# A change to a kernel

A Trainium2 kernel in raw Bass. Each change is traced through the code before it is run; then its result is given, and at the end why.

## The inputs

From the reference program:

~~~python
D_MODEL = 1024
BATCH = 1
SEQ = 512
DEPTH = 2
GRID_W = 64
CTX_LEN = 256
EPS = 1e-6
ADA_CHUNKS = 6
MLA_HEADS = 4
MLA_NOPE = 64
MLA_ROPE = 32
MLA_QK = MLA_NOPE + MLA_ROPE
MLA_V = 64
MLA_Q_LORA = 192
MLA_KV_LORA = 128
ROPE_THETA = 10000.0
Q_BLOCK = 128
GDN_HEADS = 4
GDN_DK = 128
GDN_DV = 128
GDN_CONV = 3
GDN_CHUNK = 64
POOL_WINDOWS = (2, 4, 8, 16)
POOL_GROUP = 64
POOL_WIDTH = POOL_GROUP * len(POOL_WINDOWS)
D_MIX = MLA_HEADS * MLA_V + GDN_HEADS * GDN_DV + POOL_WIDTH
N_EXPERTS = 16
EC_CAPACITY_FACTOR = 2
D_EXPERT = 512
IN_SPLITS = (MLA_Q_LORA, MLA_KV_LORA, MLA_ROPE,
             GDN_HEADS * GDN_DK, GDN_HEADS * GDN_DK, GDN_HEADS * GDN_DV, GDN_HEADS * GDN_DV,
             2 * GDN_HEADS, 2 * GDN_HEADS, POOL_WIDTH)
IN_COLS = sum(IN_SPLITS)
kernel_name = "hybrid_mla_gdn_pool_ecmoe_dit"
~~~

The reference program's inputs, by name, type and shape:

~~~text
x: float32 [1, 512, 1024]
c: float32 [1, 1024]
ctx: float32 [1, 256, 1024]
c_ctx: float32 [1024]
ada_w: float32 [2, 1024, 6144]
ada_b: float32 [2, 6144]
norm1_g: float32 [2, 1024]
norm2_g: float32 [2, 1024]
w_in: float32 [2, 1024, 2672]
mla_q_a_norm: float32 [2, 192]
mla_w_uq: float32 [2, 192, 384]
mla_kv_a_norm: float32 [2, 128]
mla_w_ukv: float32 [2, 128, 512]
mla_q_norm: float32 [2, 96]
mla_k_norm: float32 [2, 96]
gdn_conv_w: float32 [2, 3, 1536]
gdn_a_log: float32 [2, 2, 4]
gdn_dt_bias: float32 [2, 2, 4]
gdn_norm_g: float32 [2, 128]
pool_w: float32 [2, 4, 64, 64]
pool_scale: float32 [2, 256]
w_out: float32 [2, 1024, 1024]
moe_router: float32 [2, 1024, 16]
moe_w_gate: float32 [2, 16, 1024, 512]
moe_w_up: float32 [2, 16, 1024, 512]
moe_w_down: float32 [2, 16, 512, 1024]
~~~

## The kernel

This version passes the check below. Parts that the changes do not touch are left out, as marked.

~~~python
from contextlib import ExitStack
import numpy as np
import concourse.bass as bass
from concourse import mybir
F32 = mybir.dt.float32
ALU = mybir.AluOpType
ACT = mybir.ActivationFunctionType
AX = mybir.AxisListType
P = 128
D = 1024
KD = D // P
CTX = 256
SEQ = 512
T = CTX + SEQ
NT = T // P
CT = CTX // P
# ... lines 17 to 20 left out
H = 4
NOPE, ROPE, DV = 64, 32, 64
QK = NOPE + ROPE
Q_LORA, KV_LORA = 192, 128
GH = 4
# ... lines 26 to 28 left out
N_EXP = 16
F_EXP = 512
FK = F_EXP // P
CAP_L = 2 * SEQ // N_EXP
CAP_C = 2 * CTX // N_EXP
CAP = CAP_L + CAP_C
PAIRS = N_EXP // 2
# ... lines 36 to 49 left out
SEGS = ((0, CTX), (CTX, SEQ))
COL_ADA, COL_N1, COL_N2, COL_CONV, COL_KV, COL_GN, COL_Q, COL_PS = 0, 48, 56, 64, 100, 101, 102, 104
N_COLS = 106
# ... lines 53 to 88 left out
def build_program(nc, A, out):
    ctx = ExitStack()
    with ctx:
        def sb(name, shape):
            return ctx.enter_context(nc.sbuf_tensor(name, shape, F32))
        def sem(name):
            return ctx.enter_context(nc.semaphore(name))
        xT = sb("xT", [P, KD, T])
        hT = sb("hT", [P, KD, T])
# ... lines 98 to 100 left out
        dT = sb("dT", [P, 2, T])
        arena = sb("arena", [P, 12 * T])
        ident = sb("ident", [P, P])
        ones = sb("ones", [P, P])
# ... lines 105 to 109 left out
        pstage = hT[:, 0, 0:P]
        cstage = arena[0:16, 11 * T:11 * T + P]
        cols = sb("cols", [P, N_COLS])
# ... lines 113 to 115 left out
        wuq = sb("wuq", [P, 2, H * QK])
        wukv = sb("wukv", [P, H * (NOPE + DV)])
        poolw = sb("poolw", [P, 2, P])
# ... lines 119 to 121 left out
        eps = sb("eps", [P, 2])
        small = sb("small", [P, 640])
        psum = ctx.enter_context(nc.psum_tensor("psum", [P, BANKS, 512], F32))
        mixT = hT
        mods_of = [modraw[:, l * 6 * KD:(l + 1) * 6 * KD, :] for l in range(DEPTH)]
        amod_of = [amods[:, l, :, :, :] for l in range(DEPTH)]
        def at(t, first, shape):
            n = int(np.prod(shape))
            v = t[:, first:first + n]
            if len(shape) == 2:
                return v.rearrange("p (a b) -> p a b", a=shape[0])
            if len(shape) == 3:
                return v.rearrange("p (a b c) -> p a b c", a=shape[0], b=shape[1])
            if len(shape) == 4:
                return v.rearrange("p (a b c d) -> p a b c d", a=shape[0], b=shape[1], c=shape[2])
            return v
# ... lines 138 to 143 stand in the diff
        BB = at(big, 3 * UW, (UW,))
        rows = at(arena, 10 * T, (2, H, QK))
        rtmp = at(arena, 10 * T + 2 * H * QK, (H, QK))
        rot1 = at(arena, 10 * T + 3 * H * QK, (H, ROPE))
        rot2 = at(arena, 10 * T + 3 * H * QK + H * ROPE, (H, 2, 2, ROPE // 4))
        assert 3 * H * QK + 2 * H * ROPE <= 2 * T
        abrow = arena[0:16, 0:T]
        krow = arena[0:ROPE, 4 * T:5 * T]
# ... lines 152 to 159 left out
        qkvT = at(big, 0, (12, T))
        KT = at(arena, 0, (H, T))
        QT = at(arena, 4 * T, (H, T))
# ... lines 163 to 169 stand in the diff
        gAT = [at(arena, o, (GH, P)) for o in dir_at]
        gML = [at(arena, o + G1, (GH, P)) for o in dir_at]
        gX = [at(arena, o + 2 * G1, (GH, 2, P)) for o in dir_at]
        gD = [at(arena, o + 2 * G1, (GH, P)) for o in dir_at]
        gY = [at(arena, o + 4 * G1, (GH, P)) for o in dir_at]
        gQK = [at(arena, o + 5 * G1, (GH, P)) for o in dir_at]
        gKD = [at(arena, o + 6 * G1, (GH, P)) for o in dir_at]
        gQG = [at(arena, o + 7 * G1, (GH, P)) for o in dir_at]
        S = at(arena, 2 * GW, (2, GH, P))
        szT = at(sz, 0, (4, T))
        szrow = sz[0:2, 0:ADA_FIRST * SLOT_COLS]
        dTrow = dT[0:2, :, :].rearrange("p c t -> p (c t)")
        assert ADA_GROUP * SLOT_COLS <= 2 * T
        hrow = at(big, 0, (NT, D))
# ... lines 184 to 188 left out
        G = [at(arena, t * N_EXP * CAP_L, (N_EXP, CAP_L)) for t in range(SEQ // P)]
        G += [at(arena, (SEQ // P) * N_EXP * CAP_L + t * N_EXP * CAP_C, (N_EXP, CAP_C)) for t in range(CT)]
        at_m = N_EXP * (SEQ // P * CAP_L + CT * CAP_C)
        NW = 1 + N_EXP
        mrow = arena[0:NW, at_m:at_m + N_EXP * CAP]
        tokaff = at(arena, at_m + N_EXP * CAP, (NT, NW))
        affT = at(sz, 0, (T,))
        tkw = at(sz, T, (T,))
        sel = at(sz, 2 * T, (T,))
        csum = at(sz, 3 * T, (T,))
        xs = at(arena, 0, (KD, 2, CAP))
        hid = at(arena, 1536, (2, FK, CAP))
        sg = at(arena, 2304, (2, 2, CAP))
        ylat = at(arena, 2688, (D,))
        yctx = at(arena, 2688 + D, (D,))
# ... lines 204 to 214 left out
        rden = small[:, 416:420]
        gt4 = small[:, 420:436].rearrange("p (d w h) -> p d w h", d=2, w=2)
        aff = small[:, 436:532].rearrange("p (i e) -> p i e", i=NT)
# ... lines 218 to 224 left out
        idx = ctx.enter_context(nc.sbuf_tensor("idx", [P, 2, PAIRS], mybir.dt.uint32))
        hD = [nc.dram_tensor("h_rows_%s" % n, (SEGS[g][1], D), F32).ap() for g, n in enumerate(("ctx", "lat"))]
# ... lines 227 to 232 left out
        s_xin = sem("s_xin")
        s_out = sem("s_out")
        s_outrow = sem("s_outrow")
# ... lines 236 to 242 stand in the diff
        where = {}
        uses = [0] * BANKS
        turn = [0]
# ... lines 246 to 248 left out
        def product_ready(eng, key, i=None):
            b, n, per = where[key]
            eng.wait_ge(bank_full[b], plus(n + 1, per, i))
            return psum[:, b, :]
        def read_out(ins, key):
            ins.then_inc(bank_free[where[key][0]], 1)
        def evacuated(eng, key, i=None):
            b, n, per = where[key]
            eng.wait_ge(bank_free[b], plus(n + 1, per, i))
        def attended(eng, l, calls, n):
            i, h = calls[n]
            if h == H - 1:
# ... lines 261 to 266 stand in the diff
            return (n // 4, n % 4) if n < 8 else ((n - 8) // 2, 4 + n % 2)
        def ada_keys(group):
            return [("ar",) + x for x in ADA_LATER[group * ADA_GROUP:(group + 1) * ADA_GROUP]]
        assert ADA_GROUPS == NT + 1
        def channel_parameters(eng, l):
            for dst, src in (
# ... lines 273 to 280 left out
                    (pstage[COL_PS:COL_PS + 2, :], A["pool_scale"][l].rearrange("(r p) -> r p", p=P))):
# ... lines 282 to 284 left out
        def _(pe):
            held = []
            def claim(key):
                while turn[0] % BANKS in held:
                    turn[0] += 1
                b = turn[0] % BANKS
                turn[0] += 1
                if uses[b]:
                    pe.wait_ge(bank_free[b], uses[b])
                where[key] = (b, uses[b], 0)
                uses[b] += 1
                return psum[:, b, :]
            def done(ins, key):
                ins.then_inc(bank_full[where[key][0]], 1)
            def last_use(ins, key=None):
                if key is None:
                    freed[0] += 1
                    ins.then_inc(slot_used, 1)
                    freed_by.append(freed[0])
                else:
                    freed_by.append((key, None))
            def weights(name):
                n = len(loads)
                loads.append(name)
                pe.wait_ge(slot_full[n % SLOTS], 16 * (n // SLOTS + 1))
                return ring[:, n % SLOTS, :].rearrange("p (k c) -> p k c", k=KD)
# ... lines 311 to 365 left out
            for l in range(DEPTH):
                s = sems[l]
                need_ctx = l < DEPTH - 1
                tiles = range(NT) if need_ctx else range(CT, NT)
# ... lines 370 to 383 left out
                def chunk(key, w, c0, c1, which):
                    bs = [(g, claim(key + (g,))) for g in which]
                    for k in range(KD):
                        if key[2] == "pool0":
                            pe.wait_ge(s["h1"], k + 1)
                        for g, b in bs:
                            t0, n = SEGS[g]
                            m = pe.matmul(b[0:c1 - c0, 0:n], lhsT=w[:, k, c0:c1], rhs=hT[:, k, t0:t0 + n],
                                          start=k == 0, stop=k == KD - 1)
                            if k == KD - 1:
                                done(m, key + (g,))
# ... lines 395 to 435 left out
                jobs = [("k", i) for i in range(NT)] + [("q", i) for i in tiles]
                pe.wait_ge(s["par"], 16 * PAR_DMAS)
                def project(n):
                    kind, i = jobs[n]
                    t = slice(i * P, (i + 1) * P)
                    key = (kind, l, i)
                    b = claim(key)
                    if kind == "k":
                        m = pe.matmul(b[:, 0:512], lhsT=KVG[:, t], rhs=wukv[:, :], start=True, stop=True)
                    else:
                        pe.matmul(b[:, 0:H * QK], lhsT=QG0[:, t], rhs=wuq[:, 0, :], start=True, stop=False)
                        m = pe.matmul(b[:, 0:H * QK], lhsT=QG1[0:64, t], rhs=wuq[0:64, 1, :], start=False, stop=True)
                    done(m, key)
                def turn_rows(n):
                    kind, i = jobs[n]
                    key = (kind + "t", l, i)
                    b = claim(key)
                    pe.wait_ge(s["row2"], n + 1)
                    for h in range(H):
                        m = pe.transpose(b[0:QK, h * P:(h + 1) * P], rows[:, n % 2, h, :], ident[:, :])
                    done(m, key)
                def qkv(m):
                    if m % 2 == 0:
                        qkv_w[0] = weights(("in", l, 4 + m // 2))
                    chunk(("in", l, "qkv%d" % m), qkv_w[0], m % 2 * P, (m % 2 + 1) * P, (0, 1))
                    if m % 2:
                        last_use(None, ("in", l, "qkv%d" % m, 1))
# ... lines 463 to 465 left out
                for n in range(len(jobs)):
                    if n + 2 < len(jobs):
                        project(n + 2)
                    turn_rows(n)
                    if n % 2:
# ... lines 471 to 489 stand in the diff
                def scores(i, h):
                    k0 = 0
                    for part, nk in enumerate(keys_of(i)):
                        key = ("s", l, i, h, part)
                        b = claim(key)
                        done(pe.matmul(b[:, 0:nk * P], lhsT=QT[0:QK, h, i * P:(i + 1) * P],
                                       rhs=KT[0:QK, h, k0:k0 + nk * P], start=True, stop=True), key)
# ... lines 497 to 502 stand in the diff
                    if h == 0:
                        obank = claim(("o", l, i))
# ... lines 505 to 510 stand in the diff
                    for part, nk in enumerate(keys_of(i)):
                        key = ("pt", l, i, h, part)
                        b = claim(key)
                        for j in range(nk):
                            m = pe.transpose(b[:, j * P:(j + 1) * P], PR[:, (k0 + j) * P:(k0 + j + 1) * P],
# ... lines 516 to 521 stand in the diff
                        m = pe.matmul(obank[:, h * DV:(h + 1) * DV], lhsT=PT[:, j, :],
                                      rhs=V[:, j, h * DV:(h + 1) * DV], start=j == 0, stop=j == k0 - 1)
                    if h < H - 1:
                        m.then_inc(s["pv"], 1)
                    else:
                        done(m, ("o", l, i))
                        held.remove(where[("o", l, i)][0])
                        key = ("at", l, i)
# ... lines 530 to 546 stand in the diff
                        c0 = (d * NT + i) * GH
                        m = pe.matmul(b[:, c0:c0 + GH], lhsT=tri[:, d, :], rhs=gb[:, 0, i, d * GH:(d + 1) * GH],
                                      start=True, stop=True)
                done(m, ("gc", l))
                pe.wait_ge(s["lmul"], 2 * GH)
                pe.wait_ge(s["qkv"], 24)
                def heads(key, f, wait=None):
                    b = claim(key)
                    for h in range(GH):
                        m = f(b[:, h * P:(h + 1) * P], h)
                    done(m, key)
                for j in range(NT):
# ... lines 559 to 561 left out
                    for d in range(2):
                        key = ("g", l, j, d)
                        b = claim(key)
                        pe.wait_ge(s["tg"], 2 * j + d + 1)
                        done(pe.matmul(b, lhsT=ones[:, :], rhs=gML[d].rearrange("p h c -> p (h c)"), start=True,
                                       stop=True), key)
                    for d in range(2):
                        heads(("kk", l, j, d), lambda o, h: pe.matmul(
                            o, lhsT=qkvT[:, GH + h, tt[d]], rhs=qkvT[:, GH + h, tt[d]], start=True, stop=True))
                        if use_o[d]:
                            heads(("qk", l, j, d), lambda o, h: pe.matmul(
                                o, lhsT=qkvT[:, GH + h, tt[d]], rhs=qkvT[:, h, tt[d]], start=True, stop=True))
                    if l == 0 and j:
                        ada_columns(("am", j), dTrow, ada_keys(j - 1))
                    for d in range(2):
                        evacuated(pe, ("kk", l, j, d))
                        heads(("at2", l, j, d), lambda o, h: pe.transpose(o, gY[d][:, h, :], ident[:, :]))
# ... lines 579 to 614 left out
                    for d in range(2):
# ... lines 616 to 621 left out
                        for h in range(GH):
                            o = b[:, h * P:(h + 1) * P]
                            m = pe.matmul(o, lhsT=gX[d][:, h, 1, :], rhs=gY[d][:, h, :], start=True, stop=j == 0)
                            if j:
                                m = pe.matmul(o, lhsT=gML[d][:, h, :], rhs=S[:, d, h, :], start=False, stop=True)
                        done(m, key)
                    for d in range(2):
                        evacuated(pe, ("v", l, j, d))
                        if use_o[d]:
                            key = ("go", l, j, d)
                            b = claim(key)
# ... lines 633 to 635 left out
                            for h in range(GH):
                                o = b[:, h * P:(h + 1) * P]
                                if j:
                                    pe.matmul(o, lhsT=S[:, d, h, :], rhs=gQG[d][:, h, :], start=True, stop=False)
                                m = pe.matmul(o, lhsT=gY[d][:, h, :], rhs=gQK[d][:, h, :], start=j == 0, stop=True)
                            done(m, key)
# ... lines 642 to 650 left out
                for h in range(GH):
                    pe.wait_ge(s["osq"], h + 1)
                    for g in segs:
                        t0, n = SEGS[g]
                        key = ("on", l, h, g)
                        b = claim(key)
                        done(pe.matmul(b[:, 0:n], lhsT=ones[:, :], rhs=sqb[:, h % 2, t0:t0 + n], start=True,
                                       stop=True), key)
# ... lines 659 to 665 stand in the diff
                    for c in range(2):
                        for g in segs:
                            t0, n = SEGS[g]
                            key = ("y", l, 2 * j + c, g)
                            b = claim(key)
                            for k in range(KD):
                                m = pe.matmul(b[:, 0:n], lhsT=w[:, k, c * P:(c + 1) * P], rhs=mixT[:, k, t0:t0 + n],
                                              start=k == 0, stop=k == KD - 1)
                            done(m, key)
                    last_use(None, ("y", l, 2 * j + 1, 1))
                sum_over_partitions(l, 2, "sq2", "sqd2")
                bs = [(g, claim(("rtT", l, g))) for g in segs]
                for k in range(KD):
                    pe.wait_ge(s["h2"], k + 1)
                    for g, b in bs:
                        t0, n = SEGS[g]
                        m = pe.matmul(b[0:N_EXP, 0:n], lhsT=router[:, k, :], rhs=hT[:, k, t0:t0 + n], start=k == 0,
                                      stop=k == KD - 1)
                        if k == KD - 1:
                            done(m, ("rtT", l, g))
                for g in segs:
                    evacuated(pe, ("rtT", l, g))
                token_rows(("rt", l), rtrow, tiles)
                for i in tiles:
                    for q in range(2):
                        key = ("hr", l, i, q)
                        b = claim(key)
                        for j in range(4):
                            m = pe.transpose(b[:, j * P:(j + 1) * P], hT[:, 4 * q + j, i * P:(i + 1) * P],
                                             ident[:, :])
                        done(m, key)
                pe.wait_ge(s["aff"], 1)
# ... lines 698 to 704 left out
                pe.wait_ge(s["sel"], len(segs))
# ... lines 706 to 714 left out
                bs = {x: claim(("mr", l, x)) for x, _, _, _ in parts}
                order = list(range(CT, NT)) + (list(range(CT)) if need_ctx else [])
                for x, ts, e0, e1 in parts:
                    for t in ts:
                        pe.wait_ge(s["G"], order.index(t) + 1)
# ... lines 720 to 739 left out
                def pair(claim_, done_, weights_, free_, here, i, nxt):
# ... lines 741 to 764 left out
                    if nxt is not None:
                        pe.wait_ge(s["gath"], nxt)
# ... lines 767 to 770 left out
                    pe.wait_ge(s["S"], plus(1, 1, i) if i is not None else PAIRS)
# ... lines 772 to 797 left out
                pe.wait_ge(s["gath"], per_pair)
# ... lines 799 to 810 left out
                with pe.Fori(0, PAIRS - 1) as i:
# ... lines 812 to 815 left out
                    def done2(ins, name):
                        ins.then_inc(bank_full[where[("moe", l, name)][0]], 1)
# ... lines 818 to 855 left out
        def _(sp):
# ... lines 857 to 919 left out
        def _(act):
# ... lines 921 to 923 left out
            act.dma_start(arena[0:8, 11 * T:11 * T + P], A["c"].rearrange("b (k p) -> (b k) p", p=P)).then_inc(s_const, 16)
            act.dma_start(arena[8:16, 11 * T:11 * T + P], A["c_ctx"].rearrange("(k p) -> k p", p=P)).then_inc(s_const, 16)
            act.wait_ge(sems[0]["zero"], 1)
            channel_parameters(act, 0)
            def squares(l, which, k):
# ... lines 929 to 932 left out
                act.activation(sqb[:, k % 2, t0:T], xT[:, k, t0:T], ACT.Square).then_inc(s["sq%d" % which], 1)
            def inverse_roots(l, dst, keys, bias, scale):
                for key in keys:
                    t0, n = SEGS[key[-1]]
                    b = product_ready(act, key)
                    read_out(act.activation(dst[:, t0:t0 + n], b[:, 0:n], ACT.Ln, bias=bias, scale=scale), key)
                for key in keys:
                    evacuated(act, key)
                t0 = min(SEGS[key[-1]][0] for key in keys)
                act.activation(dst[:, t0:T], dst[:, t0:T], ACT.Exp, scale=-0.5).then_inc(sems[l]["rinv"], 1)
# ... lines 943 to 980 left out
            for l in range(DEPTH):
                s = sems[l]
                need_ctx = l < DEPTH - 1
                tiles = range(NT) if need_ctx else range(CT, NT)
                segs = (0, 1) if need_ctx else (1,)
                t_first = tiles[0] * P
# ... lines 987 to 1005 left out
                for name, dst, m, gs in (("ql0", SQ0, P, segs), ("ql1", SQ1, 64, segs), ("kv", SQK, P, (0, 1))):
                    for g in gs:
                        t0, n = SEGS[g]
                        b = product_ready(act, ("in", l, name, g))
                        act.activation(dst[0:m, t0:t0 + n], b[0:m, 0:n], ACT.Square).then_inc(s["sqm"], 1)
# ... lines 1011 to 1018 left out
                jobs = [("k", i) for i in range(NT)] + [("q", i) for i in tiles]
                def turned(n):
                    kind, i = jobs[n]
                    key = (kind + "t", l, i)
                    b = product_ready(act, key)
                    dst = (KT if kind == "k" else QT)[0:QK, :, i * P:(i + 1) * P]
                    read_out(act.copy(dst, b[0:QK, :].rearrange("p (h c) -> p h c", h=H)), key)
                def middle_tap(m):
                    for g in (0, 1):
                        t0, w = SEGS[g]
                        b = product_ready(act, ("in", l, "qkv%d" % m, g))
                        cc = COL_CONV + 12 + m
                        act.activation(qkvT[:, m, t0:t0 + w], b[:, 0:w], ACT.Copy, scale=cols[:, cc:cc + 1]
                                       ).then_inc(s["cv1"], 1)
                def silu(m):
                    for g in (0, 1):
                        t0, w = SEGS[g]
                        evacuated(act, ("in", l, "qkv%d" % m, g))
                        act.activation(qkvT[:, m, t0:t0 + w], qkvT[:, m, t0:t0 + w], ACT.Silu).then_inc(s["qkv"], 1)
                for n in range(len(jobs)):
                    act.wait_ge(s["row1"], n + 1)
                    act.activation(ss4[:, n % 2, :], ss4[:, n % 2, :], ACT.Sqrt, bias=eps[:, 0:1],
# ... lines 1041 to 1047 left out
                turned(len(jobs) - 1)
                middle_tap(len(jobs) // 2 - 1)
                act.wait_ge(s["abraw"], 1)
                act.activation(abe[:, :, :], abe[:, :, :], ACT.Exp, scale=-1.0).then_inc(s["abexp"], 1)
                act.activation(abw[:, 1, :, :], abw[:, 1, :, :], ACT.Exp, scale=-1.0)
# ... lines 1053 to 1079 stand in the diff
                        product_ready(act, ("pt", l, pi, ph, 0 if pi < CT else 1))
                    if h == 0 and i - tiles[0] >= 2:
                        evacuated(act, ("o", l, i - 2))
                    k0 = 0
# ... lines 1084 to 1091 left out
                        turned_att(i - 1)
                    if len(parts) == 2:
                        key = ("pt", l, i, h, 1)
                        b = product_ready(act, key)
# ... lines 1096 to 1118 stand in the diff
                    ti = [tile_of(d, j) for d in range(2)]
                    use_o = [need_ctx or i >= CT for i in ti]
                    for d in range(2):
                        b = product_ready(act, ("g", l, j, d))
# ... lines 1123 to 1130 left out
                    for d in range(2):
                        b = product_ready(act, ("at2", l, j, d))
                        read_out(act.copy(gAT[d].rearrange("p h c -> p (h c)"), b), ("at2", l, j, d))
                    for n in range(1, LEVELS):
# ... lines 1135 to 1138 left out
                        for d in range(2):
# ... lines 1140 to 1142 left out
                            read_out(act.copy(gX[d][:, 0:2, x0:2, :], b[:, :, x0:2, :]), key)
# ... lines 1144 to 1174 left out
                act.activation(aff[:, tiles[0]:NT, :], aff[:, tiles[0]:NT, :], ACT.Exp).then_inc(s["rexp"], 1)
# ... lines 1176 to 1178 left out
                for g in segs:
# ... lines 1180 to 1183 left out
                    act.dma_start(hD[g].rearrange("(i p) d -> p i d", p=P), hrow[:, t0:t0 + n, :]
                                  ).then_inc(s["hrow"], 16)
# ... lines 1186 to 1220 left out
        def _(dve):
# ... lines 1222 to 1226 left out
            def norm(l, which):
# ... lines 1228 to 1230 left out
                dve.wait_ge(s["rinv"], 1 if which == 1 else 2 + 3 * GH)
# ... lines 1232 to 1246 left out
            for l in range(DEPTH):
                s = sems[l]
                need_ctx = l < DEPTH - 1
                tiles = range(NT) if need_ctx else range(CT, NT)
                segs = (0, 1) if need_ctx else (1,)
                i0 = tiles[0]
                t_first = i0 * P
                b = product_ready(dve, ("cols", l))
                read_out(dve.tensor_copy(cols[:, :], b[:, 0:N_COLS]), ("cols", l))
# ... lines 1256 to 1290 left out
                jobs = [("k", i) for i in range(NT)] + [("q", i) for i in tiles]
# ... lines 1292 to 1313 left out
                def norm_rows(n):
# ... lines 1315 to 1317 left out
                    dve.tensor_tensor(r, r, ss4[:, n % 2, :].unsqueeze(2).to_broadcast([P, H, QK]), ALU.mult
                                      ).then_inc(s["rowa"], 1)
                def outer_taps(m):
                    for g in (0, 1):
                        t0, n = SEGS[g]
                        key = ("in", l, "qkv%d" % m, g)
                        b = product_ready(dve, key)
                        dve.wait_ge(s["cv1"], 2 * m + g + 1)
                        a = qkvT[:, m, t0 + 1:t0 + n]
                        link(dve.scalar_tensor_tensor(out=a, in0=b[:, 0:n - 1], scalar=cols[:, COL_CONV + m:
                                                      COL_CONV + m + 1], in1=a, op0=ALU.mult, op1=ALU.add), l)
                        a = qkvT[:, m, t0:t0 + n - 1]
                        cc = COL_CONV + 24 + m
                        read_out(dve.scalar_tensor_tensor(out=a, in0=b[:, 1:n], scalar=cols[:, cc:cc + 1], in1=a,
                                                          op0=ALU.mult, op1=ALU.add), key)
                scale_rows(0)
                for n in range(len(jobs)):
                    if n + 1 < len(jobs):
# ... lines 1336 to 1339 left out
                outer_taps(len(jobs) // 2 - 1)
# ... lines 1341 to 1343 left out
                dve.scalar_tensor_tensor(out=gb[:, 0, :, :], in0=abe[:, :, :], scalar=-1.0,
                                         in1=ealog.unsqueeze(1).to_broadcast([P, NT, 8]), op0=ALU.mult, op1=ALU.mult)
                link(dve.tensor_scalar(abw[:, 1, :, :], abw[:, 1, :, :], 1.0, None, ALU.add), l)
# ... lines 1347 to 1359 stand in the diff
                    parts = (CT,) if i < CT else (4, 2)
                    if n >= 2:
                        pi, ph = calls[n - 2]
# ... lines 1363 to 1371 left out
                for n, (i, h) in enumerate(calls):
                    if n + 1 < len(calls):
# ... lines 1374 to 1377 left out
                    if n:
                        attended(dve, l, calls, n - 1)
                    read_out(dve.tensor_copy(PT[:, 0:nk, :].rearrange("p j c -> p (j c)"), b[:, 0:nk * P]), key)
                    if h == H - 1:
                        if i >= CT:
                            link(dve.tensor_tensor(rden, sm[:, i % 2, :, 0], sm[:, i % 2, :, 1], ALU.add), l)
# ... lines 1384 to 1399 stand in the diff
                for d in range(2):
                    link(dve.tensor_tensor(bg[:, d, :, :], bg[:, d, :, :], gb[:, 1, :, d * GH:(d + 1) * GH],
                                           ALU.mult), l)
                for j in range(NT):
# ... lines 1404 to 1406 left out
                    for d in range(2):
# ... lines 1408 to 1411 left out
                        dve.tensor_tensor(gAT[d], b, g1.unsqueeze(2).to_broadcast([P, GH, P]), ALU.subtract)
# ... lines 1413 to 1428 left out
                    for n in range(1, LEVELS):
                        for d in range(2):
                            key = ("y", l, j, d, n)
                            b = product_ready(dve, key).rearrange("p (h c) -> p h c", h=GH)
                            read_out(dve.tensor_tensor(gY[d], ident[:, :].unsqueeze(1).to_broadcast([P, GH, P]), b,
# ... lines 1434 to 1479 left out
                for h in range(GH):
                    dve.wait_ge(s["rinv"], 2 + 2 * GH + h)
# ... lines 1482 to 1504 left out
                dve.tensor_copy(rt6[:, i0:NT], rt6[:, i0:NT]).then_inc(s["rmax"], 1)
# ... lines 1506 to 1508 left out
                dve.wait_ge(s["rexp"], 1)
                link(dve.tensor_reduce(rt6[:, i0:NT], a, AX.X, ALU.add), l)
                link(dve.reciprocal(rt6[:, i0:NT], rt6[:, i0:NT]), l)
                dve.tensor_tensor(a, a, r, ALU.mult).then_inc(s["aff"], 1)
                for g in segs:
# ... lines 1514 to 1536 left out
                    dve.tensor_scalar(se, se, -1.0, None, ALU.add).then_inc(s["sel"], 1)
# ... lines 1538 to 1545 left out
                for t in list(range(CT, NT)) + (list(range(CT)) if need_ctx else []):
                    g, cap = (G[t - CT], CAP_L) if t >= CT else (G[SEQ // P + t], CAP_C)
                    dve.tensor_tensor(g, iota[:, 0:cap].unsqueeze(1).to_broadcast([P, N_EXP, cap]),
                                      slotc[:, t, :].unsqueeze(2).to_broadcast([P, N_EXP, cap]), ALU.is_equal
                                      ).then_inc(s["G"], 1)
                for g in reversed(segs):
# ... lines 1552 to 1555 left out
                    dve.tensor_copy(idx[0:n, g, :].unsqueeze(2), number).then_inc(s["idx"], 1)
# ... lines 1557 to 1564 left out
                dve.wait_ge(s["tok"], 1)
# ... lines 1566 to 1570 left out
                def pair(here, i, nxt):
                    now = gcol[:, bass.ds(i, 1), :] if i is not None else gcol[:, PAIRS - 1:PAIRS, :]
                    dve.tensor_copy(gnow.unsqueeze(1), now).then_inc(s["cur"], 1)
                    dve.wait_ge(s["cur"], plus(1, 1, i) if i is not None else PAIRS)
# ... lines 1575 to 1579 left out
                    m.then_inc(s["S"], 1)
# ... lines 1581 to 1614 left out
        def _(pool):
            chain = [0, 0]
            def link(ins, l):
                chain[l] += 1
                ins.then_inc(sems[l]["pool_e"], 1)
                pool.wait_ge(sems[l]["pool_e"], chain[l])
            pool.memset(pstage[:, :], 0.0)
            pool.memset(poolw[:, :, :], 0.0).then_inc(sems[0]["zero"], 1)
            pool.memset(ones[:, :], 1.0)
            pool.memset(eps[:, 0:1], EPS)
            pool.memset(eps[:, 1:2], 128.0 * EPS).then_inc(s_ones, 1)
# ... lines 1626 to 1643 left out
            for l in range(DEPTH):
                s = sems[l]
                need_ctx = l < DEPTH - 1
                tiles = range(NT) if need_ctx else range(CT, NT)
# ... lines 1648 to 1683 left out
                jobs = [("k", i) for i in range(NT)] + [("q", i) for i in tiles]
# ... lines 1685 to 1703 left out
                pool.wait_ge(s["lmul"], 2 * GH)
                product_ready(pool, ("gc", l))
                for j in range(NT):
# ... lines 1707 to 1720 left out
                    for d in range(2):
# ... lines 1722 to 1724 left out
                        pool.tensor_tensor(gD[d], gD[d], gb[:, 1, ti[d], d * GH:(d + 1) * GH].unsqueeze(2)
                                           .to_broadcast([P, GH, P]), ALU.mult).then_inc(s["dm"], 1)
# ... lines 1727 to 1743 left out
                    for d in range(2):
                        evacuated(pool, ("g", l, j, d))
                        pool.tensor_tensor(gQG[d], gQG[d], qkvT[:, 0:GH, tt[d]], ALU.mult).then_inc(s["qg"], 1)
# ... lines 1747 to 1750 left out
                m.then_inc(s["tok"], 1)
                pool.wait_ge(s["hrow"], 16 * len(segs))
                pool.wait_ge(s["idx"], len(segs))
                for p in range(PAIRS):
# ... lines 1755 to 1758 left out
                    for g in reversed(segs):
                        dst, n = (xlat, 2 * CAP_L) if g else (xctx, 2 * CAP_C)
                        pool.indirect_dma_start(dst[0:n, :], None, hD[g],
                                                bass.IndirectOffsetOnAxis(ap=idx[0:n, g, p:p + 1], axis=0)
                                                ).then_inc(s["gath"], 16)
# ... lines 1764 to 1791 left out
~~~

## The check

Each version is built for the chip and then run in the instruction-level simulator with its race detector on. The run must end, and the outputs must be finite and agree with the reference within bounds. A version can fail by a data race, a semaphore race, a deadlock, NaN or inf, wrong values, a read of memory that it has not written, or a refusal by the build. The simulator fills memory that was never written with NaN and refuses most reads of bytes that still belong to an earlier tile.

## Change 1, to the kernel above

~~~diff
--- before.py
+++ after.py
@@ -138,6 +138,7 @@
         sqb = at(arena, 0, (2, T))
         rstd = at(arena, 2 * T, (T,))
         rs_gdn = at(arena, 2 * T, (2, T))
+        l2b = at(arena, 10 * T, (2, T))
         UW = T + 4 * PAD
         U = at(big, 0, (2, UW))
         BA = at(big, 2 * UW, (UW,))
@@ -163,7 +164,6 @@
         V = at(arena, 8 * T, (NT, H * DV))
         PR = at(arena, 10 * T, (T,))
         PT = at(arena, 11 * T, (NT, P))
-        att = dT[:, 0, 0:H * DV]
         G1 = GH * P
         GW = 8 * G1
         dir_at = [d * GW for d in range(2)]
@@ -236,7 +236,7 @@
         NAMES = ["zero", "pcol", "par", "mods1", "mods2", "rinv", "sq1", "sqd1", "hx1", "h1", "sq2", "sqd2", "hx2", "h2", "upad", "pool", "sqm",
                  "abraw", "abexp", "abln", "gbd", "row1", "rowr", "rowa", "row2", "nm", "pv", "cv1", "qkv", "lsq",
                  "lmul", "egc", "bg", "tg", "xg", "dcl", "dex", "dm", "x1", "ml", "qg", "osq", "mixd", "rmax",
-                 "rexp", "aff", "sel", "G", "hrow", "tok", "idx", "gath", "cur", "S", "dve", "pool_e"]
+                 "rexp", "aff", "sel", "G", "hrow", "att", "tok", "idx", "gath", "cur", "S", "dve", "pool_e"]
         sems = [dict((n, sem("%s_%d" % (n, l))) for n in NAMES) for l in range(DEPTH)]
         freed_by = []
         freed = [0]
@@ -261,6 +261,8 @@
                 product_ready(eng, ("o", l, i))
             else:
                 eng.wait_ge(sems[l]["pv"], n - n // H)
+        def att_of(i):
+            return QT[:, 2:4, i * P:(i + 1) * P]
         def tile_of(d, j):
             return j if d == 0 else (CT - 1 - j if j < CT else NT + CT - 1 - j)
         def expert_part(n):
@@ -471,19 +473,33 @@
                         qkv(n // 2)
                 for m in range(len(jobs) // 2, 12):
                     qkv(m)
-                for j in range(2):
-                    w = weights(("in", l, 10 + j))
-                    for c in range(2):
-                        chunk(("in", l, "z%d" % (2 * j + c)), w, c * P, (c + 1) * P, segs)
-                    last_use(None, ("in", l, "z%d" % (2 * j + 1), 1))
-                for c in range(2):
-                    for g in segs:
-                        key = ("pm", l, c, g)
-                        b = claim(key)
-                        pe.wait_ge(s["pool"], c + 1)
-                        t0, n = SEGS[g]
-                        done(pe.matmul(b[:, 0:n], lhsT=poolw[:, c, :], rhs=dT[:, c, t0:t0 + n], start=True,
-                                       stop=True), key)
+                    if m >= 8:
+                        for c in (2 * m - 16, 2 * m - 15):
+                            pe.wait_ge(s["lsq"], c + 1)
+                            for g in (0, 1):
+                                t0, n = SEGS[g]
+                                key = ("ln", l, c, g)
+                                b = claim(key)
+                                done(pe.matmul(b[:, 0:n], lhsT=ones[:, :], rhs=l2b[:, c % 2, t0:t0 + n], start=True,
+                                               stop=True), key)
+                def gate_steps():
+                    for m in range(4):
+                        if m % 2 == 0:
+                            w = weights(("in", l, 10 + m // 2))
+                        bs = [(g, ("in", l, "z%d" % m, g)) for g in segs]
+                        bs = [(g, key, claim(key)) for g, key in bs]
+                        held.extend(where[key][0] for _, key, _ in bs)
+                        for k in range(KD):
+                            for g, key, b in bs:
+                                t0, n = SEGS[g]
+                                x = pe.matmul(b[:, 0:n], lhsT=w[:, k, m % 2 * P:(m % 2 + 1) * P],
+                                              rhs=hT[:, k, t0:t0 + n], start=k == 0, stop=k == KD - 1)
+                                if k == KD - 1:
+                                    done(x, key)
+                                    held.remove(where[key][0])
+                            if k == KD - 1 and m % 2:
+                                last_use(None, key)
+                            yield
                 calls = [(i, h) for i in tiles for h in range(H)]
                 def keys_of(i):
                     return (CT,) if i < CT else (4, 2)
@@ -497,6 +513,7 @@
                         k0 += nk * P
                 evacuated(pe, (jobs[-1][0] + "t", l, jobs[-1][1]))
                 evacuated(pe, (jobs[-2][0] + "t", l, jobs[-2][1]))
+                gate = gate_steps()
                 scores(*calls[0])
                 obank = None
                 for n, (i, h) in enumerate(calls):
@@ -505,6 +522,7 @@
                         held.append(where[("o", l, i)][0])
                     if n + 1 < len(calls):
                         scores(*calls[n + 1])
+                    next(gate, None)
                     for part in range(len(keys_of(i))):
                         evacuated(pe, ("s", l, i, h, part))
                     k0 = 0
@@ -516,6 +534,7 @@
                                              ident[:, :])
                         done(m, key)
                         k0 += nk
+                    next(gate, None)
                     for part in range(len(keys_of(i))):
                         evacuated(pe, ("pt", l, i, h, part))
                     for j in range(k0):
@@ -530,17 +549,18 @@
                         b = claim(key)
                         evacuated(pe, ("o", l, i))
                         for c in range(2):
-                            m = pe.transpose(b[:, c * P:(c + 1) * P], att[:, c * P:(c + 1) * P], ident[:, :])
+                            m = pe.transpose(b[:, c * P:(c + 1) * P], att_of(i)[:, c, :], ident[:, :])
                         done(m, key)
-                for c in range(2 * GH):
-                    pe.wait_ge(s["lsq"], c + 1)
-                    for g in (0, 1):
+                for c in range(2):
+                    for g in segs:
+                        key = ("pm", l, c, g)
+                        b = claim(key)
+                        pe.wait_ge(s["pool"], c + 1)
                         t0, n = SEGS[g]
-                        key = ("ln", l, c, g)
-                        b = claim(key)
-                        done(pe.matmul(b[:, 0:n], lhsT=ones[:, :], rhs=sqb[:, c % 2, t0:t0 + n], start=True,
+                        done(pe.matmul(b[:, 0:n], lhsT=poolw[:, c, :], rhs=dT[:, c, t0:t0 + n], start=True,
                                        stop=True), key)
                 b = claim(("gc", l))
+                pe.wait_ge(s["att"], 1)
                 pe.wait_ge(s["gbd"], 1)
                 for d in range(2):
                     for i in range(NT):
@@ -659,7 +679,6 @@
                 for c in range(2):
                     for g in segs:
                         evacuated(pe, ("pm", l, c, g))
-                evacuated(pe, ("at", l, NT - 1))
                 pe.wait_ge(s["mixd"], GH)
                 for j in range(4):
                     w = weights(("out", l, j))
@@ -1053,27 +1072,43 @@
                 act.activation(ealog, gpar[:, 0, :], ACT.Exp)
                 act.wait_ge(s["abexp"], 1)
                 act.activation(abe[:, :, :], abe[:, :, :], ACT.Ln, bias=ones[:, 0:1]).then_inc(s["abln"], 1)
+                def lsquare(c):
+                    act.wait_ge(s["qkv"], 2 * (c + 1))
+                    if c >= 2:
+                        act.wait_ge(s["lmul"], c - 1)
+                    act.activation(l2b[:, c % 2, :], qkvT[:, c, :], ACT.Square).then_inc(s["lsq"], 1)
                 silus = 0
                 for m in range(len(jobs) // 2, 12):
                     middle_tap(m)
-                    while silus < min(m, 2 * (m - len(jobs) // 2 + 1)):
+                    while silus < min(m, 4 * (m - len(jobs) // 2 + 1), 8):
                         silu(silus)
                         silus += 1
+                    if m >= 8:
+                        for c in (2 * m - 16, 2 * m - 15):
+                            q = c < GH
+                            inverse_roots(l, l2b[:, c % 2, :], [("ln", l, c, g) for g in (0, 1)],
+                                          eps[:, 1:2] if q else eps[:, 0:1], 128.0 if q else 1.0)
+                    if 7 <= m <= 10:
+                        lsquare(2 * m - 14)
+                        lsquare(2 * m - 13)
                 while silus < 12:
                     silu(silus)
                     silus += 1
-                for m in range(4):
-                    for g in segs:
-                        t0, n = SEGS[g]
-                        b = product_ready(act, ("in", l, "z%d" % m, g))
-                        read_out(act.activation(szT[:, m, t0:t0 + n], b[:, 0:n], ACT.Silu), ("in", l, "z%d" % m, g))
                 calls = [(i, h) for i in tiles for h in range(H)]
                 def turned_att(i):
                     b = product_ready(act, ("at", l, i))
-                    read_out(act.copy(mixT[:, 0:2, i * P:(i + 1) * P],
+                    read_out(act.copy(QT[:, 0:2, i * P:(i + 1) * P],
                                       b[:, 0:2 * P].rearrange("p (c t) -> p c t", c=2)), ("at", l, i))
+                def gate_out(m):
+                    for g in segs:
+                        t0, w = SEGS[g]
+                        key = ("in", l, "z%d" % m, g)
+                        b = product_ready(act, key)
+                        read_out(act.copy(szT[:, m, t0:t0 + w], b[:, 0:w]), key)
                 for n, (i, h) in enumerate(calls):
                     parts = (CT,) if i < CT else (4, 2)
+                    if n and n % 4 == 0 and n <= 16:
+                        gate_out(n // 4 - 1)
                     act.wait_ge(s["nm"], n + 1)
                     if n:
                         pi, ph = calls[n - 1]
@@ -1096,23 +1131,16 @@
                         if n:
                             attended(act, l, calls, n - 1)
                         read_out(act.copy(PT[:, 4:6, :].rearrange("p j c -> p (j c)"), b[:, 0:2 * P]), key)
+                if len(calls) <= 16:
+                    gate_out(3)
                 turned_att(NT - 1)
-                product_ready(act, ("o", l, NT - 1))
-                def lsquare(c):
-                    if c >= 2:
-                        product_ready(act, ("ln", l, c - 2, 1))
-                    act.activation(sqb[:, c % 2, :], qkvT[:, c, :], ACT.Square).then_inc(s["lsq"], 1)
-                act.wait_ge(s["qkv"], 24)
-                lsquare(0)
-                lsquare(1)
-                for c in range(2 * GH):
-                    if c >= 2:
-                        act.wait_ge(s["lmul"], c - 1)
-                    q = c < GH
-                    inverse_roots(l, rs_gdn[:, c % 2, :], [("ln", l, c, g) for g in (0, 1)],
-                                  eps[:, 1:2] if q else eps[:, 0:1], 128.0 if q else 1.0)
-                    if c + 2 < 2 * GH:
-                        lsquare(c + 2)
+                for i in tiles:
+                    evacuated(act, ("at", l, i))
+                act.copy(mixT[:, 0:2, t_first:T], QT[:, 0:2, t_first:T]).then_inc(s["att"], 1)
+                for m in range(4):
+                    for g in segs:
+                        evacuated(act, ("in", l, "z%d" % m, g))
+                    act.activation(szT[:, m, t_first:T], szT[:, m, t_first:T], ACT.Silu)
                 evacuated(act, ("gc", l))
                 act.activation(bg[:, :, :, :], gc[:, :, :, :], ACT.Exp).then_inc(s["egc"], 1)
                 for j in range(NT):
@@ -1347,13 +1375,11 @@
                 dve.reciprocal(gb[:, 1, :, :], abw[:, 1, :, :]).then_inc(s["gbd"], 1)
                 for m in range(len(jobs) // 2, 12):
                     outer_taps(m)
-                for c in range(2):
-                    for g in segs:
-                        t0, n = SEGS[g]
-                        b = product_ready(dve, ("pm", l, c, g))
-                        read_out(dve.tensor_scalar(mixT[:, 6 + c, t0:t0 + n], b[:, 0:n],
-                                                   cols[:, COL_PS + c:COL_PS + c + 1], None, ALU.mult),
-                                 ("pm", l, c, g))
+                    if m >= 8:
+                        for c in (2 * m - 16, 2 * m - 15):
+                            dve.wait_ge(s["rinv"], 2 + c)
+                            dve.tensor_tensor(qkvT[:, c, :], qkvT[:, c, :], l2b[:, c % 2, :], ALU.mult
+                                              ).then_inc(s["lmul"], 1)
                 calls = [(i, h) for i in tiles for h in range(H)]
                 def row_max(n):
                     i, h = calls[n]
@@ -1384,16 +1410,20 @@
                         else:
                             link(dve.tensor_copy(rden, sm[:, i % 2, :, 0]), l)
                         link(dve.reciprocal(rden, rden), l)
-                        if i > i0:
-                            product_ready(dve, ("at", l, i - 1))
                         b = product_ready(dve, ("o", l, i))
-                        read_out(dve.tensor_tensor(att.rearrange("p (h c) -> p h c", h=H), b[:, 0:H * DV].rearrange(
-                            "p (h c) -> p h c", h=H), rden.unsqueeze(2).to_broadcast([P, H, DV]), ALU.mult),
-                            ("o", l, i))
-                for c in range(2 * GH):
-                    dve.wait_ge(s["rinv"], 2 + c)
-                    dve.tensor_tensor(qkvT[:, c, :], qkvT[:, c, :], rs_gdn[:, c % 2, :], ALU.mult
-                                      ).then_inc(s["lmul"], 1)
+                        for c in range(2):
+                            m = dve.tensor_tensor(
+                                att_of(i)[:, c, :].rearrange("p (h c) -> p h c", h=2),
+                                b[:, c * P:(c + 1) * P].rearrange("p (h c) -> p h c", h=2),
+                                rden[:, 2 * c:2 * c + 2].unsqueeze(2).to_broadcast([P, 2, DV]), ALU.mult)
+                        read_out(m, ("o", l, i))
+                for c in range(2):
+                    for g in segs:
+                        t0, n = SEGS[g]
+                        b = product_ready(dve, ("pm", l, c, g))
+                        read_out(dve.tensor_scalar(mixT[:, 6 + c, t0:t0 + n], b[:, 0:n],
+                                                   cols[:, COL_PS + c:COL_PS + c + 1], None, ALU.mult),
+                                 ("pm", l, c, g))
                 b = product_ready(dve, ("gc", l))
                 read_out(dve.tensor_copy(gc.rearrange("p d i h -> p (d i h)"), b[:, 0:2 * NT * GH]), ("gc", l))
                 dve.wait_ge(s["egc"], 1)
~~~

### Trace

1. Hunks in order.
- Names: `l2b` is added at arena 10T..12T (T = 768). `att` in `dT` is removed. Semaphore `att` is added. `att_of(i)` is QT heads 2:4, columns of tile i.
- PE: the `ln` matmuls move into the qkv loop (m >= 8). The z products become the generator `gate_steps`, stepped twice per attention call. The `pm` matmuls move behind attention. `gc` waits `att`, and the late wait on `at` goes.
- ACT: `lsquare` and `inverse_roots` move into the tap loop on `l2b`. `turned_att` writes QT[:, 0:2]. `gate_out` copies z raw. One copy to mixT and an in-place Silu follow attention.
- DVE: the `lmul` products move into the tap loop. Attention output goes to `att_of(i)` in two instructions. `pm` scaling moves behind attention.

2. Arena. KT is 0..4T, QT 4T..8T, V 8T..10T (6*256 = 2T). `l2b` lies on rows/rtmp/rot and on PR (10T) and PT (11T), but not on V. Can `lsquare(0)` overwrite `rows` while PE reads it? ACT issues it after `turned(len(jobs) - 1)`, whose `product_ready` follows the last row transposes, and those waited on `row2`. The row scratch feeds that chain. The bodies of the row jobs are partly left out; the printed chain closes this.

3. Does `lsquare` wait for silus not yet issued? l=0, len//2 = 6: at m=6 the silus reach min(6,4,8) = 4; at m=7 min(7,8,8) = 7; at m=8 they reach 8. `lsquare(0),(1)` at m=7 need qkv >= 4, and 14 increments are issued. `lsquare(6),(7)` at m=10 need 16, and 16 are issued. l=1, len//2 = 5: 4, 6, 7, 8 at m=5..8, also enough. `silu(6)` at m=7 needs `outer_taps(6)`, which DVE reaches without `rinv`.

4. Cycle PE/ACT/DVE at m=8. PE runs qkv(8), then waits lsq >= 1, supplied by ACT at m=7. ACT does `middle_tap(8)`, `silu(7)`, the roots for c=0,1, then `lsquare(2)` on lmul >= 1. DVE does `outer_taps(8)` (cv1 already supplied), then waits rinv >= 2 and increments lmul. At m=11, c=6,7 go the same way. `rinv` counts 2+c keep the old order of increments, and the `on` roots still come after 2+2*GH-1. Eight banks with six claims per m: `ln3` g0 reuses `ln0` g0, which ACT has read at m=8. There is no cycle.

5. `l2b` hazards. Ln writes a segment after that segment's matmul is done. Exp follows `evacuated(act, key)`, so its read of Ln's result has a wait. `lsquare(c)` for c >= 2 has lmul >= c-1, so DVE's read of that half is over, and PE's read was met by the roots. PR is first written by ACT after `nm` >= 1, an increment that DVE reaches after its `lmul` 6 and 7. The body of `row_max` is left out, but DVE calls it after the tap loop, and the Trainium skill's page on the Tensor engine calls the Vector queue strict FIFO.

6. `att_of(i)` overwrites QT heads 2,3 of tile i. Are those scores finished? DVE waits `product_ready(dve, ("o", l, i))`, set by the last pv matmul, which comes after all four heads' scores of tile i. Scores fetched ahead belong to tile i+1, other columns. Shapes: 128 columns as 2x64, b[:, c*128:...], rden[:, 2c:2c+2], which match heads 2c and 2c+1. All 128 partitions are written, so the transposes read no stale rows 96..127. `read_out(m)` sits on the second instruction of one FIFO engine, so the first precedes it. The removed wait on `at` i-1 guarded a shared `att`; each tile has its own columns now.

7. `turned_att` into QT[:, 0:2, tile i] comes after `at`, therefore after tile i's scores. The final copy has `evacuated(act, ("at", l, i))` for every tile, closing the same-engine read after write.

8. mixT is hT: can the copy or the `pm` scaling destroy hT while z matmuls read it? The gate has 32 steps. l=0 gives 48 calls of `next`; l=1 gives 16*2 = 32, where the 32nd runs m=3, k=7 including `last_use`. `gate_out` runs at n=4,8,12,16 for l=0; for l=1 n ends at 15 and `gate_out(3)` follows under `len(calls) <= 16`. So ACT met every z before the copy. DVE's write waits for `pm`, which PE issues after the gates; matmuls complete in program order, as the Trainium skill's page on the Tensor engine says.

9. Banks in attention. Held: o plus two z for l=0 (one for l=1), leaving at least five. A latent call claims s,s,p,p. With five banks, p(n) reaches back to s(n) and p(n-1), never to s(n+1), and s(n+1) reaches p(n-2), p(n-1) once the ring is steady. At a tile edge with `at` in bank B: o B+1, s B+2,3, z B+4,5, p B+6,7, then s(n+3) takes B and needs `turned_att`. Its guard is left out; in the earlier code p(n+2) took B, and ACT's call n+2 (h = 1) already needs that product's second part before its `PT[:, 4:6]` copy, so `turned_att` had to be at h <= 1. At h=1 it is reached without s(n+3). s(n+3) part 1 can wait on s(n+2), whose evacuation needs only PE work up to p(n+1).

10. Does `gate_out` deadlock? z of m ends at PE call n=4m+3, second step, behind `evacuated` of s(n), which ACT did in call n. ACT meets it at the top of call 4m+4. PE at that point may wait on an old z bank, which ACT frees before `nm`. No cycle. `held.remove` comes at k=7 and `done` precedes reuse, so the counts per bank stay in order. Weight loads keep the order 10, 11, then out; the `last_use` key is the last segment's.

11. szT: the raw copy, then `evacuated`, then Silu over t_first:T, which equals the written segments (256..768 for l=1). The printed DVE head loop waits `rinv` 2+2*GH+h, increments ACT issues later on the same queue.

12. GDN start. `lmul` is early now, so pool's order rests on `product_ready(pool, ("gc", l))`. `gc` follows `pe.wait_ge(s["att"], 1)` and all attention matmuls, so QT, V, PR and PT are dead. The out products are behind the same `att` wait, replacing the removed `evacuated` on `at`. `dT` is read by `pm` before `gc`; its later row use is in the GDN loop, and its writer is left out.

13. Semaphores: two more, about 114 in the per-layer list.

14. No fault was found. The riskiest new access is the overwriting of hT as mixT after attention, closed by `gate_out` for all four m and by `pm` following the gates on PE. Next is the bank rotation with z held, which has a free order. Unseen lines leave a residue of doubt about waits tied to moved products. The forecast is a pass.

Verdict before the run: it passes the check (chance of passing: 82 in 100).

### Result

The version passed the check.

## Why change 1 passed

A near version deadlocked:

~~~text
DeadlockException: Deadlock detected!
simulate(): machine quiescent with 22 timeline(s) still parked — deadlock:
  core 0 I-10558: parked on SemWait { wait: SyncWait { sync_type: semaphore, id: 109, ant_name: Some("bank_full2"), wait_mode: sem_ge_imm, wait_value: Some(131), wait_reg: None }, receive_overhead_ns: 8 }
  core 0 I-13139: parked on SemWait { wait: SyncWait { sync_type: semaphore, id: 110, ant_name: Some("bank_full3"), wait_mode: sem_ge_imm, wait_value: Some(135), wait_reg: None }, receive_overhead_ns: 7 }
[cut]
~~~

From that version to this one:

~~~diff
--- before.py
+++ after.py
@@ -1132,7 +1132,7 @@
                             attended(act, l, calls, n - 1)
                         read_out(act.copy(PT[:, 4:6, :].rearrange("p j c -> p (j c)"), b[:, 0:2 * P]), key)
-                turned_att(NT - 1)
                 if len(calls) <= 16:
                     gate_out(3)
+                turned_att(NT - 1)
                 for i in tiles:
                     evacuated(act, ("at", l, i))
~~~

The weakest place is the tail of layer 1's attention. There `calls` has 16 entries, so the loop runs only `gate_out(0)` to `gate_out(2)`; the fourth z product is left to the line after it.

Take eight banks (the line defining `BANKS` is not printed) and let call 12 claim o in bank B. Then scores 13 take B+1 and B+2, and z3 takes B+3. Up to call 15, `claim` skips B and B+3 as `held`; the last `pt` pair takes B+1 and B+2. z3 leaves `held` in call 15, o leaves just before `b = claim(key)` for `at`, and the next bank is B+3. PE therefore waits there on `bank_free` until ACT has read z3.

In this version `gate_out(3)` precedes `turned_att(NT - 1)`, so the read comes. In the near version ACT waits for `at` first, PE for z3's reader: a cycle.

The message names no keys. Likely `bank_full2` is ACT's wait for `at` and `bank_full3` DVE's for the first `pm` product, which would take the following bank. PE's own wait is not in the printed part. The deciding rule comes from the code: `claim` waits for the bank's previous reader.

On a chip. No chip run of this version is shown, and a pass in the simulator leaves that open.

The trace in hindsight. The forecast was right, but the trace did not close the place nearest to failure. Step 8 saw `gate_out(3)` after the loop and used it only to order the copy. Step 9 ran the bank rotation at inner tile edges, never at the last one, where `at` lands on z3's bank. Its "s(n+1) reaches p(n-2), p(n-1)" is also false: with five free banks the two parts of s(n+1) reuse the second bank of p(n-2) and the first bank of s(n); the pass shows that no deadlock came of it. Step 10 says "ACT meets it at the top of call 4m+4"; for m=3 in layer 1 that would be call 16, while `calls` ends at 15, so ACT meets it after the loop, and "No cycle" was not tested there. Steps 2, 5 and 9 lean partly on left-out bodies. The simulator pass settles their doubts for the simulated run only.

To carry over. When a product is held in a rotating set of PSUM banks across a loop, work out which later claim reuses its bank in the shortest trip count, and check that the reader frees it before waiting for that later product.
